# A change to a kernel

A Trainium2 kernel in raw Bass. Each change is traced through the code before it is run; then its result is given, and at the end why.

## The inputs

From the reference program:

~~~python
D_MODEL = 1024
BATCH = 1
SEQ = 1024
DEPTH = 2
DEC_BATCH = 8
DEC_SEQ = 4
PAST_LEN = 256
PAGE_SIZE = 128
N_A_LAYERS = DEPTH // 2
N_B_LAYERS = DEPTH - N_A_LAYERS
D_RNN = D_MODEL
N_LRU_BLOCKS = 8
LRU_BLOCK = D_RNN // N_LRU_BLOCKS
LRU_C = 8.0
CONV_A_WIDTH = 4
N_HEADS = 16
HEAD_DIM = D_MODEL // N_HEADS
D_FF = 3 * D_MODEL
CONV_F_WIDTH = 3
Q_BLOCK = 128
FORGET_BIAS_OFFSET = 3.0
RMS_EPS = 1e-6
kernel_name = "yoco_hawk_fox_convffn_step"
~~~

The reference program's inputs, by name, type and shape:

~~~text
x_prompt: float32 [1, 1024, 1024]
x_sample: float32 [8, 4, 1024]
cache_k: float32 [20, 128, 16, 64]
cache_v: float32 [20, 128, 16, 64]
cache_logf: float32 [20, 128, 16]
state_lru_h: float32 [1, 8, 1024]
state_lru_conv: float32 [1, 8, 3, 1024]
state_ffn_conv: float32 [2, 8, 2, 3072]
page_table: int32 [8, 2]
norm_a_g: float32 [1, 1024]
w_a_in: float32 [1, 1024, 2048]
conv_a_w: float32 [1, 4, 1024]
conv_a_b: float32 [1, 1024]
w_a_gate: float32 [1, 8, 128, 256]
b_a_gate: float32 [1, 8, 256]
lru_lambda: float32 [1, 1024]
w_a_out: float32 [1, 1024, 1024]
norm_f_g: float32 [2, 1024]
w_f_in: float32 [2, 1024, 6144]
conv_f_w: float32 [2, 3, 3072]
conv_f_b: float32 [2, 3072]
w_f_out: float32 [2, 3072, 1024]
norm_kv_g: float32 [1024]
w_kv: float32 [1024, 2064]
b_forget: float32 [16]
norm_b_g: float32 [1, 1024]
w_q: float32 [1, 1024, 1024]
w_o: float32 [1, 1024, 1024]
norm_out_g: float32 [1024]
~~~

## The kernel

This version passes the check below. Parts that the changes do not touch are left out, as marked.

~~~python
from contextlib import ExitStack
import numpy as np
import concourse.bass as bass
from concourse import mybir
F32 = mybir.dt.float32
F32R = mybir.dt.float32r
BF16 = mybir.dt.bfloat16
I32 = mybir.dt.int32
ALU = mybir.AluOpType
ACT = mybir.ActivationFunctionType
P = 128
D = 1024
KT = D // P
SEQ = 1024
DB, DS = 8, 4
NS = DB * DS
T = SEQ + NS
CH = T // 3
TAIL = SEQ - 2 * CH
NH, HD = 16, 64
NHP = NH // 2
PAST, PAGE = 256, 128
NPG = PAST // PAGE
# ... lines 24 to 27 left out
NQB = SEQ // P
# ... lines 29 to 31 left out
SCALE = HD ** -0.5
DK = PAST + NS
YCHUNKS = [(0, 384), (384, 768), (768, 1056)]
B_CONSTS = 6 + DB * NPG
UNITS = 1 + 2 * NQB
J_AOUT, J_F0 = 2 * KT, 3 * KT
def rec_job(n):
    return max(2 * n - 1, 0)
def branch_job(n):
    return min(2 * n + 2, J_AOUT - 1)
J_FG = J_F0 + FSTEPS * FJ
J_QKV = J_FG + 1
# ... lines 44 to 54 stand in the diff
        base = (nc.sbuf_base + 31) // 32 * 32
        end = [base]
        def at(name, shape, dt, offset):
            return nc.alloc_sbuf_tensor_at(name, shape, dt, offset=offset)
        def region(floats):
# ... lines 60 to 63 left out
        def sem(name):
            return ctx.enter_context(nc.semaphore(name))
        o_x7 = end[0] + 4 * (KT - 1) * T
        X = at("X", [P, KT, T], F32, region(KT * T))
        o_x = region(2 * KT * T)
        end_x = o_x + 8 * KT * T
        XH = at("XH", [P, KT, T], F32R, o_x)
        XL = at("XL", [P, KT, T], F32R, o_x + 4 * KT * T)
        o_y = region(2 * KT * T)
# ... lines 73 to 78 left out
        RS = at("RS", [P, T], F32, region(T))
# ... lines 80 to 86 left out
        rcol = at("rcol", [P, 16], F32, region(16))
# ... lines 88 to 100 left out
        XCH = at("XCH", [P, T], F32R, o); o += 4 * T
# ... lines 102 to 106 left out
        SQ = [GR[:, 0, :], GR[:, 1, :], GI[:, 0, :], GI[:, 1, :], TM[:, 0, :], TM[:, 1, :], U[:, 0, :], U[:, 1, :]]
# ... lines 108 to 126 left out
        fos = at("fos", [P, FT, DB, WF - 1], F32, o_s + 4 * 136)
        o = o_y
        QS = at("QS", [P, T], F32, o); o += 4 * T
        KS = at("KS", [P, T], F32, o); o += 4 * T
        QHL, KHH, KLL = [], [], []
        for h in range(2):
            QHL.append(at(f"QHL{h}", [P, SEQ], F32R, o)); o += 4 * SEQ
            KHH.append(at(f"KHH{h}", [P, SEQ], F32R, o)); o += 4 * SEQ
# ... lines 135 to 146 stand in the diff
        DFc = at("DFc", [P, DK], F32, o); o += 4 * DK
        SEL = at("SEL", [P, 2 * NS], F32, o); o += 8 * NS
        QD = at("QD", [P, DB, 2, DS], F32, o); o += 8 * NS
        assert o <= end_y
        CC = at("CC", [P, DB, PAST], F32, o_u)
        QXd = at("QXd", [P, DB, DB * 2 * DS + 2 * DS], F32, o_c)
        QX = QXd[:, :, :].rearrange("p a b -> p (a b)")[:, 0:2 * NS * DB].rearrange("p (b c) -> p b c", b=DB)
        DM = at("DM", [2 * NS, DK], F32, o_c + 4 * 576)
        VN = at("VN", [NS, P], F32, o_p + 8 * SEQ)
        PTD = at("PTD", [P, 3 * 2 * NS], F32, o_p + 8 * SEQ + 4 * P)
# ... lines 157 to 164 left out
        nmax = at("nmax", [P, UNITS], F32, o_t)
        lsum = at("lsum", [P, UNITS], F32, o_t + 4 * 32)
        linv = at("linv", [P, UNITS], F32, o_t + 4 * 64)
        bfg = at("bfg", [NH, 1], F32, o_t + 4 * 96)
        identB = at("identB", [P, P], BF16, o_t + 4 * 128)
        maskB = at("maskB", [P, P], BF16, o_t + 4 * 192)
        psum = ctx.enter_context(nc.psum_tensor("psum", [P, 8, 512], F32))
        def acc(slot):
# ... lines 173 to 180 stand in the diff
        w_gained, w_hi, w_ready = sem("w_gained"), sem("w_hi"), sem("w_ready")
        job_done, acc_read = sem("job_done"), sem("acc_read")
        x_hi, x_lo, sq_done, sq_sum = sem("x_hi"), sem("x_lo"), sem("sq_done"), sem("sq_sum")
        ms_done, sqrt_done, rstd_ready = sem("ms_done"), sem("sqrt_done"), sem("rstd_ready")
        gw_hi, gw_lo, lam_step = sem("gw_hi"), sem("gw_lo"), sem("lam_step")
        a_pad, a_win, a_rows, a_conv = sem("a_pad"), sem("a_win"), sem("a_rows"), sem("a_conv")
        xc_done, xc_hi, xc_lo = sem("xc_done"), sem("xc_hi"), sem("xc_lo")
        gate_mm, gate_rd = sem("gate_mm"), sem("gate_rd")
# ... lines 189 to 198 left out
        h_done, h_hi, h_lo, f_out = sem("h_done"), sem("h_hi"), sem("h_lo"), sem("f_out")
        b_const, fg_one, fg_step, fg_act = sem("b_const"), sem("fg_one"), sem("fg_step"), sem("fg_act")
        lf_ready, lf_out, nf_out = sem("lf_ready"), sem("lf_out"), sem("nf_out")
        lnt, lnx, df_mm, df_rd, qx_zero = sem("lnt"), sem("lnx"), sem("df_mm"), sem("df_rd"), sem("qx_zero")
        nf_ld, sel_ld, mask_ready = sem("nf_ld"), sem("sel_ld"), sem("mask_ready")
        logits_seen, probs_seen = sem("logits_seen"), sem("probs_seen")
        cc_ld = [sem(f"cc_ld{b}") for b in range(DB)]
        q_hi, q_lo, k_hi, k_lo, qd_done = sem("q_hi"), sem("q_lo"), sem("k_hi"), sem("k_lo"), sem("qd_done")
# ... lines 207 to 213 stand in the diff
        y_mm, y_evicted, y_squared, y_summed = sem("y_mm"), sem("y_evicted"), sem("y_squared"), sem("y_summed")
        y_col, y_root, y_rcol, y_rs = sem("y_col"), sem("y_root"), sem("y_rcol"), sem("y_rs")
        def wait(eng, s, v):
            if not isinstance(v, int) or v > 0:
                eng.wait_ge(s, v)
        def wait_apart(eng, s, v, seen):
            eng.wait_ge(s, v)
            if not isinstance(v, int):
                eng.sem_inc(seen, 1)
# ... lines 223 to 231 left out
        def load_weights(sp, src, first, per=0, step=0):
# ... lines 233 to 236 left out
        def hi_weights(act, first, per=0, step=0):
            first, per, step = fixed(first, per, step)
            if first >= J_END:
                return
            J, par, (n, gained) = first + per * step, first % 2, shape_of(first)
            if gained:
                act.wait_ge(w_gained, J - J_FG + 1)
            else:
                act.wait_ge(raw_ld[par], 16 * (first // 2 + 1 + per // 2 * step))
            wait(act, job_done, J - 1)
            nc.scalar.activation(WH[:, par, 0:n], WR[:, par, 0:n], ACT.Copy).then_inc(w_hi, 1)
        def lo_weights(dve, first, per=0, step=0):
            first, per, step = fixed(first, per, step)
            if first >= J_END:
                return
            J, par, (n, _) = first + per * step, first % 2, shape_of(first)
            dve.wait_ge(w_hi, J + 1)
            nc.vector.tensor_tensor(WL[:, par, 0:n], WR[:, par, 0:n], WH[:, par, 0:n].bitcast(F32),
                                    ALU.subtract).then_inc(w_ready, 1)
# ... lines 256 to 338 left out
        def scaled(dve, slot, out):
            return nc.vector.tensor_tensor(thirds(out), acc(slot), thirds(RS[:, :]), ALU.mult)
        block = ctx.enter_context(nc.Block())
        @block.sync
        def _(sp):
# ... lines 344 to 426 left out
            def pair(c, t):
                hp, u0, last = c + 2 * t, UNITS * c + 2 * UNITS * t, c == NHP - 1
                if c == 0:
                    keys_twice(0, 0, 0)
                sp.wait_ge(acc_read, J_QKV + 3 * c + 3 + 6 * t)
                sp.dma_start(outs["v"][hp], VS[:, :]).then_inc(v_out, 16)
                wait(sp, s_read, u0)
                sp.dma_start(NF[:, :], ins["nf"][2 * hp, :].partition_broadcast(P)).then_inc(nf_ld, 16)
                if not last:
                    load_weights(sp, ins["wqkv"][hp + 1, 1], J_QKV + 3 * c + 4, 6, t)
                sp.wait_ge(qk_done, u0 + 1)
                load_cache("cv", hp)
# ... lines 439 to 449 stand in the diff
                    load_weights(sp, ins["wqkv"][hp + 2, 0], J_QKV + 3 * c + 6, 6, t)
                if not last:
                    sp.wait_ge(acc_read, J_QKV + 3 * c + 5 + 6 * t)
                    sp.dma_start(outs["k"][hp + 1], KS[:, :]).then_inc(k_out, 16)
# ... lines 454 to 523 left out
        def _(act):
# ... lines 525 to 544 left out
            nc.scalar.activation(rcol[0:NS, 8:9], psum[0:NS, 6, 8:9], ACT.Sqrt,
                                 bias=cvec[0:NS, 0:1]).then_inc(root_ready, 1)
            act.wait_ge(rs_t, 2)
            nc.scalar.activation(RS[:, 512:SEQ], psum[:, 6, :], ACT.Copy).then_inc(rs_act, 1)
            def conv_hi(n):
                act.wait_ge(xc_done, 2 * (n + 1))
                wait(act, gate_mm, 3 * n)
                nc.scalar.activation(XCH[:, :], XC[:, n % 2, 0:T], ACT.Copy).then_inc(xc_hi, 1)
            def gate_sigmoids(n):
                if n >= 2:
                    act.wait_ge(scan_done, n - 1)
                for c in range(3):
                    act.wait_ge(gate_mm, 3 * n + c + 1)
                    for bank, out, bias in ((6, GR, 5), (7, GI, 6)):
                        nc.scalar.activation(out[:, n % 2, c * CH:(c + 1) * CH], psum[:, bank, 0:CH],
                                             ACT.Sigmoid, bias=apar[:, n, bias:bias + 1]).then_inc(gate_rd, 1)
            def gate_tanh(n):
                act.wait_ge(gate_rd, 6 * (n + 1))
                act.wait_ge(lam_step, 5)
                nc.scalar.activation(TM[:, n % 2, :], GR[:, n % 2, :], ACT.Tanh,
                                     scale=clam[:, n, 1:2]).then_inc(tanh_done, 1)
            def gate_exp(n):
                nc.scalar.activation(GR[:, n % 2, :], GR[:, n % 2, :], ACT.Exp,
                                     scale=clam[:, n, 0:1]).then_inc(a0_done, 1)
            def coefficients(n, weights=None):
                act.wait_ge(mm2_done, n + 1)
                nc.scalar.activation(GR[:, n % 2, :], GR[:, n % 2, :], ACT.Sqrt,
                                     scale=-1.0).then_inc(root_done, 1)
                if weights is not None:
                    hi_weights(act, weights)
                nc.scalar.activation(TM[:, n % 2, 0:SEQ], TM[:, n % 2, 0:SEQ], ACT.Identity,
                                     bias=cvec[:, 1:2], scale=-1.0).then_inc(a_done, 1)
                nc.scalar.activation(aS[:, n, :, 1:], TM[:, n % 2, SEQ:T].rearrange("p (b r) -> p b r", r=DS),
                                     ACT.Identity, bias=cvec[:, 1:2], scale=-1.0).then_inc(a_done, 1)
            def branch(n):
                act.wait_ge(acc_read, branch_job(n) + 1)
                nc.scalar.activation(U[:, n % 2, :], U[:, n % 2, :], ACT.Gelu_apprx_tanh).then_inc(br_gelu, 1)
            def y_split_hi(n):
                if n < KT - 1:
                    act.wait_ge(x_free, n + 1)
                else:
                    act.wait_ge(job_done, J_AOUT)
                act.wait_ge(y_done, 2 * (n + 1))
                nc.scalar.activation(YH[:, n, :], X[:, n, :], ACT.Copy).then_inc(y_hi, 1)
            hi_weights(act, 2)
            hi_weights(act, 3)
            conv_hi(0)
            for n in range(KT - 1):
                gate_sigmoids(n)
                if n == 0:
                    conv_hi(1)
                gate_tanh(n)
                if n > 0:
                    hi_weights(act, rec_job(n + 1) + 2)
                gate_exp(n)
                if n > 0:
                    conv_hi(n + 1)
                coefficients(n, branch_job(n) + 2)
                branch(n)
            for n in range(4):
                y_split_hi(n)
            gate_sigmoids(KT - 1)
            gate_tanh(KT - 1)
            gate_exp(KT - 1)
            for n in range(4, 6):
                y_split_hi(n)
            coefficients(KT - 1)
# ... lines 612 to 666 left out
            def queries_hi(c, t, h):
                act.wait_ge(acc_read, J_QKV + 3 * c + 1 + 6 * t)
                if c > 0:
                    act.wait_ge(qk_done, UNITS * (c - 1) + 1 + (h + 1) * NQB + 2 * UNITS * t)
                nc.scalar.activation(QHL[h][HALF[h], :], QS[HALF[h], 0:SEQ], ACT.Copy).then_inc(q_hi, 1)
            def keys_hi(c, t, h):
                act.wait_ge(acc_read, J_QKV + 3 * c + 2 + 6 * t)
                if c > 0:
                    act.wait_ge(qk_done, UNITS * (c - 1) + 1 + (h + 1) * NQB + 2 * UNITS * t)
# ... lines 676 to 684 stand in the diff
            def pair(c, t):
                hp, u0 = c + 2 * t, UNITS * c + 2 * UNITS * t
                def jq(r):
                    return J_QKV + 3 * c + r, 6, t
# ... lines 689 to 695 stand in the diff
                        keys_hi(c, t, 1)
                    if v == Q_SLOT and c < NHP - 1:
                        queries_hi(c + 1, t, 0)
                    if v == K_SLOT and c < NHP - 1:
                        keys_hi(c + 1, t, 0)
                    if v < UNITS:
                        rows, n = (2 * NS, DK) if v == 0 else (P, P * (UNIT_OF[v][1] + 1))
                        act.wait_ge(s_read, u0 + v + 1)
                        nc.scalar.activation(SB[0:rows, v % 2, 0:n], SB[0:rows, v % 2, 0:n], ACT.Exp,
                                             bias=nmax[0:rows, v:v + 1], scale=-1.0,
                                             accum_out=lsum[0:rows, v:v + 1]).then_inc(e_done, 1)
                    if v == 0:
# ... lines 708 to 745 stand in the diff
                hi_weights(act, J_O + d + 2)
                split_hi(act, 3, d, res_done, d + 1, gain=4)
            root(act, 3)
            ffn_layer(1)
            def y_sqrt(c):
# ... lines 751 to 754 left out
                nc.scalar.activation(rcol[:, col:col + full], bank[:, col:col + full], ACT.Sqrt,
                                     bias=cvec[:, 0:1]).then_inc(y_root, 1)
                if full < 3:
                    nc.scalar.activation(rcol[0:NS, 8:9], bank[0:NS, 8:9], ACT.Sqrt,
                                         bias=cvec[0:NS, 0:1]).then_inc(y_root, 1)
# ... lines 760 to 768 left out
        def _(pe):
            def stream_ready(p):
                return lambda k: pe.wait_ge(x_lo, KT * p + k + 1)
            def gate_chunk(n, c):
# ... lines 773 to 779 left out
                cols = slice(c * CH, (c + 1) * CH)
# ... lines 781 to 863 left out
            def pair(c, t):
                u0, last = UNITS * c + 2 * UNITS * t, c == NHP - 1
                steps = [] if last else [(r, k) for r in range(3) for k in range(KT)]
                def project():
# ... lines 868 to 870 left out
                    first = J_QKV + 3 * (c + 1) + r
                    if k == 0:
                        pe.wait_ge(w_ready, first + 1 + 6 * t)
                        pe.wait_ge(acc_read, first + 6 * t)
                    mm = k_step(k, 0, first % 2, XH, XL, KT)
                    if k == KT - 1:
                        mm.then_inc(job_done, 1)
# ... lines 878 to 888 stand in the diff
                        pe.wait_ge(s_read, u0 + v)
                    if v == 0:
                        pe.wait_ge(df_rd, 1)
                        pe.wait_ge(sel_ld, 16 * (c + 1) + 32 * t)
                        pe.wait_ge(qd_done, 4 * (c + 1) + 8 * t)
                        nc.tensor.matmul(S_ps[0:2 * NS, 0:DK], SEL[:, :], DFc[:, :], start=True, stop=False,
                                         skip_group_check=True)
                        for b in range(DB):
# ... lines 897 to 899 left out
                        nc.tensor.matmul(S_ps[0:2 * NS, PAST:DK], QD[:, :, :, :].rearrange("p b h j -> p (b h j)"),
                                         KS[:, SEQ:T], start=False, stop=True,
                                         skip_group_check=True).then_inc(qk_done, 1)
# ... lines 903 to 910 left out
                    q, n = slice(P * i, P * (i + 1)), P * (i + 1)
                    kll = KLL1_last if last and h == 1 else KLL[h]
                    for a in range(0, n, 512):
                        b = min(a + 512, n)
                        for y, part in ((KHH[h], 0), (kll, 1)):
                            nc.tensor.matmul(S_ps[:, a:b], QHL[h][:, q], y[:, a:b], start=(part == 0),
                                             stop=False, skip_group_check=True)
# ... lines 918 to 968 stand in the diff
                    if v == 0:
# ... lines 970 to 979 stand in the diff
            ffn_layer(1)
            J, par = J_END - 1, (J_END - 1) % 2
            def y_columns(c):
                pe.wait_ge(y_summed, c + 1)
                a, b = YCHUNKS[c]
                tiles = range(a // P, (b + P - 1) // P)
                for i in tiles:
                    m = min(P, b - P * i)
                    mm = nc.tensor.matmul(psum[0:m, 6 + c % 2, i:i + 1], RS[:, P * i:P * i + m], ones[:, 0:1],
                                          start=(i == tiles[0]), stop=(i == tiles[-1]), skip_group_check=True)
                mm.then_inc(y_col, 1)
            def y_spread(c):
                pe.wait_ge(y_rcol, c + 1)
                a, b = YCHUNKS[c]
                for i in range(a // P, (b + P - 1) // P):
                    m = min(P, b - P * i)
                    mm = nc.tensor.transpose(psum[:, 3 * (1 - par) + c, P * i - a:P * i - a + m],
# ... lines 997 to 1000 left out
            for c, (a, b) in enumerate(YCHUNKS):
                for k in range(FT):
                    wh, wl = WH[:, par, k * P:(k + 1) * P], WL[:, par, k * P:(k + 1) * P]
                    for w, h, part in ((wh, FYH, 0), (wh, FYL, 1), (wl, FYH, 2)):
                        mm = nc.tensor.matmul(psum[:, 3 * par + c, 0:b - a], w, h[:, k, a:b],
                                              start=(k == 0 and part == 0), stop=(k == FT - 1 and part == 2),
                                              skip_group_check=True)
# ... lines 1008 to 1017 left out
        def _(dve):
# ... lines 1019 to 1049 left out
            def rec_in(n):
                J, b = rec_job(n), n % 2
                dve.wait_ge(job_done, J + 1)
                if n >= 2:
                    dve.wait_ge(a_rows, 2 * (n - 1))
                scaled_in(dve, J % 2, RB[:, b, :], WA - 1, DS + WA - 1).then_inc(acc_read, 1)
                lo_weights(dve, J + 2)
# ... lines 1057 to 1079 left out
            def conv_lo(n):
                dve.wait_ge(xc_hi, n + 1)
                nc.vector.tensor_tensor(XCL[:, :], XC[:, n % 2, 0:T], XCH[:, :].bitcast(F32),
                                        ALU.subtract).then_inc(xc_lo, 1)
            def complement(n):
                dve.wait_ge(tanh_done, n + 1)
                dve.wait_ge(a0_done, n + 1)
                nc.vector.scalar_tensor_tensor(TM[:, n % 2, :], GR[:, n % 2, :], 1.0, TM[:, n % 2, :],
                                               ALU.add, ALU.mult).then_inc(m_done, 1)
            def minus_square(n):
                dve.wait_ge(m_done, n + 1)
                nc.vector.scalar_tensor_tensor(GR[:, n % 2, :], TM[:, n % 2, :], 2.0, TM[:, n % 2, :],
                                               ALU.subtract, ALU.mult).then_inc(mm2_done, 1)
            def i_times_xc(n):
                dve.wait_ge(gate_rd, 6 * (n + 1))
                nc.vector.tensor_tensor(GI[:, n % 2, :], GI[:, n % 2, :], XC[:, n % 2, 0:T],
                                        ALU.mult).then_inc(ix_done, 1)
            def branch_in(n):
                J = branch_job(n)
                dve.wait_ge(job_done, J + 1)
                scaled(dve, J % 2, U[:, n % 2, :]).then_inc(acc_read, 1)
                lo_weights(dve, J + 2)
            def state(n):
# ... lines 1103 to 1118 left out
            def branch_y(n):
                b = n % 2
                dve.wait_ge(br_gelu, n + 1)
                dve.wait_ge(h_dec, 2 * (n + 1))
                nc.vector.tensor_tensor(X[:, n, 0:SEQ], U[:, b, 0:SEQ], X[:, n, 0:SEQ], ALU.mult).then_inc(y_done, 1)
                nc.vector.tensor_tensor(X[:, n, SEQ:T].rearrange("p (b r) -> p b r", r=DS),
                                        U[:, b, SEQ:T].rearrange("p (b r) -> p b r", r=DS),
                                        bS[:, n, :, 1:], ALU.mult).then_inc(y_done, 1)
            def y_split_lo(n):
                dve.wait_ge(y_hi, n + 1)
                nc.vector.tensor_tensor(YL[:, n, :], X[:, n, :], YH[:, n, :].bitcast(F32),
                                        ALU.subtract).then_inc(y_lo, 1)
            rec_in(0)
            conv(0)
            rec_in(1)
            conv_lo(0)
            conv(1)
            for n in range(KT - 1):
                if n == 0:
                    conv_lo(1)
                    complement(0)
                    minus_square(0)
                else:
                    rec_in(n + 1)
                    conv(n + 1)
                    complement(n)
                    minus_square(n)
                    conv_lo(n + 1)
                i_times_xc(n)
                branch_in(n)
                state(n)
                branch_y(n)
            for n in range(4):
                y_split_lo(n)
            complement(KT - 1)
            minus_square(KT - 1)
            y_split_lo(4)
            y_split_lo(5)
            i_times_xc(KT - 1)
# ... lines 1158 to 1162 left out
            for d in range(KT):
                J = J_AOUT + d
# ... lines 1165 to 1289 left out
            def keys_lo(c, t, h):
# ... lines 1291 to 1293 left out
                if c == NHP - 1 and h == 1:
                    dve.wait_ge(q_lo, 2 * NHP)
                    dve.wait_ge(qd_done, 4 * NHP)
                kll = KLL1_last if c == NHP - 1 and h == 1 else KLL[h]
                nc.vector.tensor_tensor(kll[HALF[h], :], KS[HALF[h], 0:SEQ],
# ... lines 1299 to 1307 stand in the diff
                    decode_queries(0, 0)
                    queries_lo(0, 0, 0)
# ... lines 1310 to 1358 stand in the diff
                dve.wait_ge(o_hi, d + 1)
                nc.vector.tensor_tensor(YL[:, d, :], X[:, d, :], YH[:, d, :].bitcast(F32),
                                        ALU.subtract).then_inc(o_lo, 1)
            for d in range(KT):
                dve.wait_ge(job_done, J_O + d + 1)
                nc.vector.tensor_tensor(thirds(X[:, d, :]), acc((J_O + d) % 2), thirds(XH[:, d, :].bitcast(F32)),
                                        ALU.add).then_inc(acc_read, 1)
                lo_weights(dve, J_O + d + 2)
# ... lines 1367 to 1418 left out
    keys, t = np.arange(PAST), np.arange(PAGE)
# ... lines 1420 to 1447 left out
def kernel(x_prompt, x_sample, cache_k, cache_v, cache_logf, state_lru_h, state_lru_conv, state_ffn_conv,
# ... lines 1449 to 1496 left out
    ins = {n: nc.dram_tensor(f"in_{n}", v.shape, mybir.dt.from_np(v.dtype), kind="ExternalInput").ap()
           for n, v in arrays.items()}
    ins["nf"] = nc.dram_tensor("nf_scratch", (NH, SEQ), F32).ap()
# ... lines 1500 to 1518 left out
~~~

## The check

Each version is built for the chip and then run in the instruction-level simulator with its race detector on. The run must end, and the outputs must be finite and agree with the reference within bounds. A version can fail by a data race, a semaphore race, a deadlock, NaN or inf, wrong values, a read of memory that it has not written, or a refusal by the build. The simulator fills memory that was never written with NaN and refuses most reads of bytes that still belong to an earlier tile.

## Change 1, to the kernel above

~~~diff
--- before.py
+++ after.py
@@ -44,11 +44,12 @@
 J_O = J_QKV + 3 * NHP
 J_F1 = J_O + KT
 J_END = J_F1 + FSTEPS * FJ
-BLOCKS = [7, 0, 6, 1, 5, 2, 4, 3]
+BLOCKS = [7, 6, 1, 0, 5, 4, 3, 2]
 UNIT_OF = [None] + [(h, i) for h in range(2) for i in BLOCKS]
 SPLIT_SLOTS = [1, 7, 14]
 Q_SLOT, K_SLOT = 11, 15
-KSTEPS = [2, 1, 2] + [1] * 14 + [3, 2]
+KSTEPS = [2, 1, 1, 1, 2, 1] + [1] * 6 + [2, 1, 1, 1, 1, 2, 2]
+PVS = 1 + NQB
 def hybrid_step_kernel(nc, ins, outs):
     ctx = ExitStack()
     with ctx:
@@ -135,12 +136,12 @@
         KLL.append(at("KLL0", [P, SEQ], F32R, o)); o += 4 * SEQ
         KLL.append(at("KLL1", [P, SEQ], F32R, o_x7))
         KLL1_last = at("KLL1_last", [P, SEQ], F32R, o_y)
-        VH = at("VH", [P, NQB, P], F32R, o); o += 4 * SEQ
-        VL = at("VL", [P, NQB, P], F32R, o); o += 4 * SEQ
+        NF_last = at("NF_last", [P, SEQ], F32, o_y + 4 * T)
+        VV = at("VV", [P, NQB, 4, HD], F32R, o); o += 8 * SEQ
         SB = at("SB", [P, 2, SEQ], F32, o); o += 8 * SEQ
         o_p = o
-        PTH = [at("PTH0", [P, SEQ], F32R, o_p), at("PTH1", [P, SEQ], F32R, o_p + 12 * SEQ)]
-        PTL = [at("PTL0", [P, SEQ], F32R, o_p + 4 * SEQ), at("PTL1", [P, SEQ], F32R, o_p + 8 * SEQ)]
+        PTH = at("PTH", [P, NQB, 2, P], F32R, o_p)
+        PTL = at("PTL", [P, NQB, 2, P], F32R, o_p + 8 * SEQ)
         VS = at("VS", [P, T], F32, o_p + 12 * SEQ)
         o += 12 * SEQ + 4 * T
         NF = at("NF", [P, SEQ], F32, o); o += 4 * SEQ
@@ -173,8 +174,21 @@
             return psum[:, 3 * slot:3 * slot + 3, 0:CH]
         S_ps = psum[:, 3:5, :].rearrange("p a b -> p (a b)")
         T_ps = psum[:, 5:7, :].rearrange("p a b -> p (a b)")
+        T_alt = psum[:, 0:2, :].rearrange("p a b -> p (a b)")
         O_ps = psum[:, 7, :]
         HALF = [slice(0, HD), slice(HD, P)]
+        def t_unit(c, v):
+            return T_alt if c == NHP - 1 and v % 2 == 0 else T_ps
+        def pt_unit(buf, v):
+            return buf[:, 0:UNIT_OF[v][1] + 1, v % 2, :]
+        def t_blocks(c, v):
+            i = UNIT_OF[v][1]
+            return t_unit(c, v)[:, 0:P * (i + 1)].rearrange("p (k q) -> p k q", q=P)
+        def o_double(d):
+            return O_ps[:, 2 * P * (d % 2):2 * P * (d % 2 + 1)]
+        def out_double(d, hp):
+            h, i = UNIT_OF[2 * d + 2]
+            return X[HALF[h], hp, P * i:P * (i + 2)]
         gain_ld, ones_ld, const_ld, gw_ld = sem("gain_ld"), sem("ones_ld"), sem("const_ld"), sem("gw_ld")
         x_ld = [sem(f"x_ld{n}") for n in range(KT)]
         raw_ld = [sem("raw_ld0"), sem("raw_ld1")]
@@ -207,7 +221,7 @@
         v_t, v_hi, v_lo, vn_rd = sem("v_t"), sem("v_hi"), sem("v_lo"), sem("vn_rd")
         qk_done, s_read, e_done, rl_done = sem("qk_done"), sem("s_read"), sem("e_done"), sem("rl_done")
         p_norm, t_done, pt_hi, pt_lo = sem("p_norm"), sem("t_done"), sem("pt_hi"), sem("pt_lo")
-        pv_done, o_read = sem("pv_done"), sem("o_read")
+        pv_done, o_half, o_read = sem("pv_done"), sem("o_half"), sem("o_read")
         k_out, v_out, kh_dup, kl_dup = sem("k_out"), sem("v_out"), sem("kh_dup"), sem("kl_dup")
         o_hi, o_lo, res_done = sem("o_hi"), sem("o_lo"), sem("res_done")
         yo_done, y_out = sem("yo_done"), sem("y_out")
@@ -439,11 +453,15 @@
                 if not last:
                     sp.dma_start(SEL[:, :], ins["sel"][hp + 1]).then_inc(sel_ld, 16)
                     load_weights(sp, ins["wqkv"][hp + 1, 2], J_QKV + 3 * c + 5, 6, t)
-                    sp.wait_ge(pv_done, u0 + 1)
+                    sp.wait_ge(pv_done, PVS * c + 1 + 2 * PVS * t)
                     load_cache("ck", hp + 1)
                 keys_twice(c, t, 1)
-                sp.wait_ge(s_read, u0 + 1 + NQB)
-                sp.dma_start(NF[:, :], ins["nf"][2 * hp + 1, :].partition_broadcast(P)).then_inc(nf_ld, 16)
+                if last:
+                    sp.wait_ge(k_out, 16 * NHP)
+                else:
+                    sp.wait_ge(s_read, u0 + 1 + NQB)
+                sp.dma_start((NF_last if last else NF)[:, :],
+                             ins["nf"][2 * hp + 1, :].partition_broadcast(P)).then_inc(nf_ld, 16)
                 if c == NHP - 2:
                     load_weights(sp, ins["wo"][0], J_O)
                 elif not last:
@@ -676,9 +694,9 @@
                     act.wait_ge(kh_dup, 16 * (2 * c - 1 + h) + 64 * t)
                 nc.scalar.activation(KHH[h][HALF[h], :], KS[HALF[h], 0:SEQ], ACT.Copy).then_inc(k_hi, 1)
             def values_hi(c, t):
-                wait(act, pv_done, UNITS * c + 2 * UNITS * t)
+                wait(act, pv_done, PVS * c + 2 * PVS * t)
                 act.wait_ge(v_t, 1 + 2 * c + 4 * t)
-                nc.scalar.activation(VH[:, :, :].rearrange("p a b -> p (a b)"), T_ps[:, 0:SEQ],
+                nc.scalar.activation(VV[:, :, 1:3, :], T_ps[:, 0:SEQ].rearrange("p (a h d) -> p a h d", h=2, d=HD),
                                      ACT.Copy).then_inc(v_hi, 1)
                 act.wait_ge(v_t, 2 + 2 * c + 4 * t)
                 nc.scalar.activation(VN[:, :], O_ps[0:NS, 0:P], ACT.Copy).then_inc(vn_rd, 1)
@@ -689,7 +707,7 @@
                 if c == 0:
                     queries_hi(0, 0, 0)
                     keys_hi(0, 0, 0)
-                for v in range(UNITS + 2):
+                for v in range(UNITS + 3):
                     if v == 2:
                         queries_hi(c, t, 1)
                     if v == 3:
@@ -708,38 +726,36 @@
                         values_hi(c, t)
                     if v == 1:
                         act.wait_ge(t_done, u0 + v)
-                        nc.scalar.activation(PTD[:, 0:4 * NS], T_ps[:, 0:4 * NS], ACT.Copy)
-                        nc.scalar.activation(PTD[0:NS, 4 * NS:6 * NS], T_ps[0:NS, 4 * NS:6 * NS],
+                        T0 = t_unit(c, 0)
+                        nc.scalar.activation(PTD[:, 0:4 * NS], T0[:, 0:4 * NS], ACT.Copy)
+                        nc.scalar.activation(PTD[0:NS, 4 * NS:6 * NS], T0[0:NS, 4 * NS:6 * NS],
                                              ACT.Copy).then_inc(pt_hi, 1)
                     elif 2 <= v <= UNITS:
-                        n = P * (UNIT_OF[v - 1][1] + 1)
                         act.wait_ge(t_done, u0 + v)
-                        act.wait_ge(pv_done, u0 + max(v - 2, 1))
-                        if v == 2:
-                            act.wait_ge(v_out, 16 * (c + 1) + 32 * t)
-                        nc.scalar.activation(PTH[(v - 1) % 2][:, 0:n], T_ps[:, 0:n],
-                                             ACT.Copy).then_inc(pt_hi, 1)
-                    if v >= 2:
-                        act.wait_ge(pv_done, u0 + v - 1)
-                        if v == 2:
-                            for h in range(2):
-                                rows = slice(HD * h, HD * (h + 1))
-                                o_d = O_ps[rows, 0:2 * NS].rearrange("p (b h j) -> p b h j", h=2, j=DS)
-                                last_ = nc.scalar.activation(
-                                    X[rows, hp, SEQ:T].rearrange("p (b j) -> p b j", j=DS),
-                                    o_d[:, :, h, :], ACT.Copy)
-                            last_.then_inc(o_read, 1)
-                        else:
-                            h, i = UNIT_OF[v - 2]
-                            nc.scalar.activation(X[HD * h:HD * (h + 1), hp, P * i:P * (i + 1)],
-                                                 O_ps[0:HD, 0:P], ACT.Copy).then_inc(o_read, 1)
+                        if v >= 4 and v % 2 == 0:
+                            act.wait_ge(pv_done, PVS * c + v // 2 + 2 * PVS * t)
+                        nc.scalar.activation(pt_unit(PTH, v - 1), t_blocks(c, v - 1), ACT.Copy).then_inc(pt_hi, 1)
+                    if v == 3:
+                        act.wait_ge(pv_done, PVS * c + 1 + 2 * PVS * t)
+                        for h in range(2):
+                            o_d = O_ps[HALF[h], 0:2 * NS].rearrange("p (b h j) -> p b h j", h=2, j=DS)
+                            last_ = nc.scalar.activation(X[HALF[h], hp, SEQ:T].rearrange("p (b j) -> p b j", j=DS),
+                                                         o_d[:, :, h, :], ACT.Copy)
+                        last_.then_inc(o_half, 1)
+                    elif v >= 5 and v % 2:
+                        d = (v - 5) // 2
+                        h = UNIT_OF[2 * d + 2][0]
+                        act.wait_ge(pv_done, PVS * c + d + 2 + 2 * PVS * t)
+                        nc.scalar.activation(out_double(d, hp), o_double(d)[HALF[1 - h], :],
+                                             ACT.Copy).then_inc(o_half, 1)
                     if v in SPLIT_SLOTS and c < NHP - 1:
                         hi_weights(act, *jq(4 + SPLIT_SLOTS.index(v)))
             over_pairs(act, pair)
             hi_weights(act, J_O + 1)
             act.wait_ge(k_out, 16 * NHP)
             act.wait_ge(v_out, 16 * NHP)
-            act.wait_ge(o_read, UNITS * NHP)
+            act.wait_ge(o_half, PVS * NHP)
+            act.wait_ge(o_read, NQB * NHP)
             for d in range(KT):
                 nc.scalar.activation(YH[:, d, :], X[:, d, :], ACT.Copy).then_inc(o_hi, 1)
             for d in range(KT):
@@ -878,11 +894,12 @@
                 def values():
                     pe.wait_ge(acc_read, J_QKV + 3 * c + 3 + 6 * t)
                     wait(pe, pt_lo, (UNITS - 1) * (c + 2 * t))
-                    wait(pe, o_read, u0)
                     for kb in range(NQB):
                         mm = nc.tensor.transpose(T_ps[:, P * kb:P * (kb + 1)], VS[:, P * kb:P * (kb + 1)],
                                                  ident[:, :])
                     mm.then_inc(v_t, 1)
+                    wait(pe, o_half, PVS * c + 2 * PVS * t)
+                    wait(pe, o_read, NQB * c + 2 * NQB * t)
                     nc.tensor.transpose(O_ps[0:NS, 0:P], VS[:, SEQ:T], ident[:, :]).then_inc(v_t, 1)
                 def logits(v):
                     if v > 0 or c > 0:
@@ -918,51 +935,72 @@
                     nc.tensor.matmul(S_ps[:, n - P:n], identB[:, :], maskB[:, :], start=False, stop=True,
                                      skip_group_check=True).then_inc(qk_done, 1)
                 def turn(v):
+                    to = t_unit(c, v)
+                    if v == (1 if last else 0):
+                        pe.wait_ge(v_lo, c + 1 + 2 * t)
                     if v == 0:
-                        pe.wait_ge(v_lo, c + 1 + 2 * t)
                         wait_apart(pe, p_norm, u0 + v + 1, probs_seen)
                         for g in range(2):
-                            nc.tensor.transpose(T_ps[:, 2 * NS * g:2 * NS * (g + 1)],
+                            nc.tensor.transpose(to[:, 2 * NS * g:2 * NS * (g + 1)],
                                                 SB[0:2 * NS, 0, PAGE * g:PAGE * (g + 1)],
                                                 ident[0:2 * NS, 0:2 * NS])
-                        nc.tensor.transpose(T_ps[0:NS, 4 * NS:6 * NS], SB[0:2 * NS, 0, PAST:DK],
+                        nc.tensor.transpose(to[0:NS, 4 * NS:6 * NS], SB[0:2 * NS, 0, PAST:DK],
                                             ident[0:2 * NS, 0:2 * NS]).then_inc(t_done, 1)
                         return
-                    if v == 1:
+                    other = v - 2 if last else v - 1
+                    if other == 0:
                         pe.wait_ge(pt_hi, u0 + 1)
-                    else:
-                        pe.wait_ge(pt_lo, (UNITS - 1) * c + v - 1 + 2 * (UNITS - 1) * t)
+                    elif other > 0:
+                        pe.wait_ge(pt_lo, (UNITS - 1) * c + other + 2 * (UNITS - 1) * t)
                     pe.wait_ge(p_norm, u0 + v + 1)
                     for kb in range(UNIT_OF[v][1] + 1):
-                        mm = nc.tensor.transpose(T_ps[:, P * kb:P * (kb + 1)],
+                        mm = nc.tensor.transpose(to[:, P * kb:P * (kb + 1)],
                                                  SB[:, v % 2, P * kb:P * (kb + 1)], ident[:, :])
                     mm.then_inc(t_done, 1)
-                def product(v):
-                    if v == 0:
-                        pe.wait_ge(pt_hi, u0 + 1)
-                        pe.wait_ge(vn_rd, c + 1 + 2 * t)
-                        nc.tensor.matmul(O_ps[:, 0:2 * NS], VN[:, :], PTD[0:NS, 4 * NS:6 * NS],
-                                         start=True, stop=False, skip_group_check=True)
-                        for b in range(DB):
-                            pe.wait_ge(cc_ld[b], 32 * (2 * c + 2) + 128 * t)
-                            for g in range(NPG):
-                                cols = slice(2 * NS * g + 2 * DS * b, 2 * NS * g + 2 * DS * (b + 1))
-                                mm = nc.tensor.matmul(O_ps[:, 2 * DS * b:2 * DS * (b + 1)],
-                                                      CC[:, b, PAGE * g:PAGE * (g + 1)], PTD[:, cols],
-                                                      start=False, stop=(b == DB - 1 and g == NPG - 1),
-                                                      skip_group_check=True)
-                        mm.then_inc(pv_done, 1)
-                        return
+                def decode_product():
+                    pe.wait_ge(pt_hi, u0 + 1)
+                    pe.wait_ge(vn_rd, c + 1 + 2 * t)
+                    nc.tensor.matmul(O_ps[:, 0:2 * NS], VN[:, :], PTD[0:NS, 4 * NS:6 * NS],
+                                     start=True, stop=False, skip_group_check=True)
+                    for b in range(DB):
+                        pe.wait_ge(cc_ld[b], 32 * (2 * c + 2) + 128 * t)
+                        for g in range(NPG):
+                            cols = slice(2 * NS * g + 2 * DS * b, 2 * NS * g + 2 * DS * (b + 1))
+                            mm = nc.tensor.matmul(O_ps[:, 2 * DS * b:2 * DS * (b + 1)],
+                                                  CC[:, b, PAGE * g:PAGE * (g + 1)], PTD[:, cols],
+                                                  start=False, stop=(b == DB - 1 and g == NPG - 1),
+                                                  skip_group_check=True)
+                    mm.then_inc(pv_done, 1)
+                def product(d):
+                    v = 2 * d + 2
                     h, i = UNIT_OF[v]
                     pe.wait_ge(pt_lo, (UNITS - 1) * c + v + 2 * (UNITS - 1) * t)
-                    pe.wait_ge(o_read, u0 + v)
-                    cols = slice(HD * h, HD * (h + 1))
-                    for kb in range(i + 1):
-                        keys = slice(P * kb, P * (kb + 1))
-                        for x, y, part in ((VH, PTH, 0), (VH, PTL, 1), (VL, PTH, 2)):
-                            mm = nc.tensor.matmul(O_ps[0:HD, 0:P], x[:, kb, cols], y[v % 2][:, keys],
-                                                  start=(kb == 0 and part == 0), stop=(kb == i and part == 2))
+                    if d == 0:
+                        pe.wait_ge(o_half, PVS * c + 1 + 2 * PVS * t)
+                    wait(pe, o_read, NQB * c + d + 2 * NQB * t if c or d else 0)
+                    for kb in range(i + 2):
+                        b = 0 if kb <= i else 1
+                        vv = VV[:, kb, 2 * h:2 * h + 2, :].rearrange("p a d -> p (a d)")
+                        for y, part in ((PTH, 0), (PTL, 1)):
+                            mm = nc.tensor.matmul(o_double(d)[:, P * b:2 * P], vv,
+                                                  y[:, kb, b:2, :].rearrange("p a q -> p (a q)"),
+                                                  start=(kb == 0 and part == 0), stop=(kb == i + 1 and part == 1),
+                                                  skip_group_check=True)
                     mm.then_inc(pv_done, 1)
+                if last:
+                    logits(0)
+                    values()
+                    logits(1)
+                    for v in range(1, UNITS + 2):
+                        if v + 1 < UNITS:
+                            logits(v + 1)
+                        if v == 2:
+                            decode_product()
+                        if v <= UNITS:
+                            turn(v - 1)
+                        if v >= 4 and v % 2 == 0:
+                            product((v - 4) // 2)
+                    return
                 for v in range(UNITS + 2):
                     if v < UNITS:
                         logits(v)
@@ -970,10 +1008,12 @@
                         values()
                     for _ in range(KSTEPS[v]):
                         project()
+                    if v == 2:
+                        decode_product()
+                    elif v >= 4 and v % 2 == 0:
+                        product((v - 4) // 2)
                     if 1 <= v <= UNITS:
                         turn(v - 1)
-                    if v >= 2:
-                        product(v - 2)
             over_pairs(pe, pair)
             for d in range(KT):
                 job(pe, J_O + d, 0, 0, YH, YL, before_k=(lambda k: pe.wait_ge(o_lo, k + 1)) if d == 0 else None)
@@ -1299,9 +1339,13 @@
                                         KHH[h][HALF[h], :].bitcast(F32), ALU.subtract).then_inc(k_lo, 1)
             def values_lo(c, t):
                 dve.wait_ge(v_hi, c + 1 + 2 * t)
-                nc.vector.tensor_tensor(VL[:, :, :].rearrange("p a b -> p (a b)"), T_ps[:, 0:SEQ],
-                                        VH[:, :, :].rearrange("p a b -> p (a b)").bitcast(F32), ALU.subtract
-                                        ).then_inc(v_lo, 1)
+                nc.vector.tensor_tensor(VV[:, :, 0:4:3, :], T_ps[:, 0:SEQ].rearrange("p (a h d) -> p a h d", h=2, d=HD),
+                                        VV[:, :, 1:3, :].bitcast(F32), ALU.subtract).then_inc(v_lo, 1)
+            def add_halves(c, t, d):
+                h = UNIT_OF[2 * d + 2][0]
+                x = out_double(d, c + 2 * t)
+                dve.wait_ge(o_half, PVS * c + d + 2 + 2 * PVS * t)
+                nc.vector.tensor_tensor(x, o_double(d)[HALF[h], :], x, ALU.add).then_inc(o_read, 1)
             def pair(c, t):
                 hp, u0 = c + 2 * t, UNITS * c + 2 * UNITS * t
                 if c == 0:
@@ -1310,49 +1354,76 @@
                     keys_lo(0, 0, 0)
                 else:
                     v_in(c, t)
-                for v in range(UNITS + 1):
-                    if v < UNITS:
-                        rows, n = (2 * NS, DK) if v == 0 else (P, P * (UNIT_OF[v][1] + 1))
-                        wait(dve, t_done, u0 + max(v - 1, 0))
-                        if v in (1, 1 + NQB):
-                            dve.wait_ge(nf_ld, 16 * (2 * c + 1 + (v > 1)) + 64 * t)
-                        wait_apart(dve, qk_done, u0 + v + 1, logits_seen)
-                        nc.vector.tensor_tensor_reduce(
-                            SB[0:rows, v % 2, 0:n], S_ps[0:rows, 0:n], DM[:, :] if v == 0 else NF[:, 0:n],
-                            -SCALE, 3.0e38, ALU.add, ALU.min, nmax[0:rows, v:v + 1]).then_inc(s_read, 1)
-                    if v - 1 in SPLIT_SLOTS and c < NHP - 1:
-                        lo_weights(dve, J_QKV + 3 * c + 4 + SPLIT_SLOTS.index(v - 1), 6, t)
-                    if v == 5 and c < NHP - 1:
-                        dve.wait_ge(job_done, J_QKV + 3 * c + 4 + 6 * t)
-                        scaled(dve, 0, QS[:, :]).then_inc(acc_read, 1)
-                    if v == 13 and c < NHP - 1:
-                        dve.wait_ge(job_done, J_QKV + 3 * c + 5 + 6 * t)
-                        dve.wait_ge(k_out, 16 * (c + 1) + 32 * t)
-                        scaled(dve, 0, KS[:, :]).then_inc(acc_read, 1)
-                    if v < UNITS:
-                        dve.wait_ge(e_done, u0 + v + 1)
-                        nc.vector.reciprocal(linv[0:rows, v:v + 1], lsum[0:rows, v:v + 1]).then_inc(rl_done, 1)
-                        dve.wait_ge(rl_done, u0 + v + 1)
-                        nc.vector.tensor_scalar(SB[0:rows, v % 2, 0:n], SB[0:rows, v % 2, 0:n],
-                                                linv[0:rows, v:v + 1], None, ALU.mult).then_inc(p_norm, 1)
-                    if v == 0:
-                        values_lo(c, t)
-                    if v >= 2:
-                        m = P * (UNIT_OF[v - 1][1] + 1)
-                        dve.wait_ge(pt_hi, u0 + v)
-                        dve.wait_ge(pv_done, u0 + max(v - 2, 1))
-                        nc.vector.tensor_tensor(PTL[(v - 1) % 2][:, 0:m], T_ps[:, 0:m],
-                                                PTH[(v - 1) % 2][:, 0:m].bitcast(F32), ALU.subtract
-                                                ).then_inc(pt_lo, 1)
+                    add_halves(c - 1, t, NQB - 1)
+                def maximum(v):
+                    rows, n = (2 * NS, DK) if v == 0 else (P, P * (UNIT_OF[v][1] + 1))
+                    bias = DM if v == 0 else NF_last if c == NHP - 1 and v > NQB else NF
+                    wait(dve, t_done, u0 + max(v - 1, 0))
+                    if v in (1, 1 + NQB):
+                        dve.wait_ge(nf_ld, 16 * (2 * c + 1 + (v > 1)) + 64 * t)
+                    wait_apart(dve, qk_done, u0 + v + 1, logits_seen)
+                    nc.vector.tensor_tensor_reduce(
+                        SB[0:rows, v % 2, 0:n], S_ps[0:rows, 0:n], bias[0:rows, 0:n],
+                        -SCALE, 3.0e38, ALU.add, ALU.min, nmax[0:rows, v:v + 1]).then_inc(s_read, 1)
+                def normalise(v):
+                    rows, n = (2 * NS, DK) if v == 0 else (P, P * (UNIT_OF[v][1] + 1))
+                    dve.wait_ge(e_done, u0 + v + 1)
+                    nc.vector.reciprocal(linv[0:rows, v:v + 1], lsum[0:rows, v:v + 1]).then_inc(rl_done, 1)
+                    dve.wait_ge(rl_done, u0 + v + 1)
+                    nc.vector.tensor_scalar(SB[0:rows, v % 2, 0:n], SB[0:rows, v % 2, 0:n],
+                                            linv[0:rows, v:v + 1], None, ALU.mult).then_inc(p_norm, 1)
+                def probs_lo(v):
+                    if v == 1:
+                        dve.wait_ge(v_out, 16 * (c + 1) + 32 * t)
+                    dve.wait_ge(pt_hi, u0 + v + 1)
+                    nc.vector.tensor_tensor(pt_unit(PTL, v), t_blocks(c, v), pt_unit(PTH, v).bitcast(F32),
+                                            ALU.subtract).then_inc(pt_lo, 1)
+                def spread(v):
                     if v == 2:
                         queries_lo(c, t, 1)
                     if v == 3:
                         keys_lo(c, t, 1)
-                    if v == Q_SLOT and c < NHP - 1:
+                if c == NHP - 1:
+                    for v in range(UNITS + 4):
+                        if v < UNITS:
+                            maximum(v)
+                        if v == 1:
+                            values_lo(c, t)
+                        if v >= 6 and v % 2 == 0:
+                            add_halves(c, t, (v - 6) // 2)
+                        if 1 <= v <= UNITS:
+                            normalise(v - 1)
+                        if 3 <= v <= UNITS + 1:
+                            probs_lo(v - 2)
+                        spread(v)
+                    return
+                for v in range(UNITS + 1):
+                    if v < UNITS:
+                        maximum(v)
+                    if v >= 6 and v % 2 == 0:
+                        add_halves(c, t, (v - 6) // 2)
+                    if v - 1 in SPLIT_SLOTS:
+                        lo_weights(dve, J_QKV + 3 * c + 4 + SPLIT_SLOTS.index(v - 1), 6, t)
+                    if v == 5:
+                        dve.wait_ge(job_done, J_QKV + 3 * c + 4 + 6 * t)
+                        scaled(dve, 0, QS[:, :]).then_inc(acc_read, 1)
+                    if v < UNITS:
+                        normalise(v)
+                    if v == 12:
+                        dve.wait_ge(job_done, J_QKV + 3 * c + 5 + 6 * t)
+                        dve.wait_ge(k_out, 16 * (c + 1) + 32 * t)
+                        scaled(dve, 0, KS[:, :]).then_inc(acc_read, 1)
+                    if v == 0:
+                        values_lo(c, t)
+                    if v >= 2:
+                        probs_lo(v - 1)
+                    spread(v)
+                    if v == Q_SLOT:
                         queries_lo(c + 1, t, 0)
                         decode_queries(c + 1, t)
-                    if v == K_SLOT and c < NHP - 1:
+                    if v == K_SLOT:
                         keys_lo(c + 1, t, 0)
+                add_halves(c, t, NQB - 2)
             over_pairs(dve, pair)
             lo_weights(dve, J_O + 1)
             for d in range(KT):
~~~

### Trace

1. The hunks in order.
- Tables: BLOCKS becomes [7,6,1,0,5,4,3,2]; KSTEPS is respread; PVS = 9.
- Layout: NF_last at o_y+4T; VV replaces VH and VL; PTH and PTL each become [P,8,2,P].
- Helpers: t_unit (T_alt on banks 0-1), o_double (halves of bank 7), out_double. New semaphore o_half.
- SP: pv_done recounted; last pair's second NF load goes to NF_last after k_out.
- ACT: values_hi, 20 slots, PTH copies, half copies from O_ps, final waits.
- PE: values waits, turn, decode_product, product per pair of units, separate last-pair order.
- DVE: values_lo, add_halves, maximum/normalise/probs_lo, v_out wait moved here, KS slot 13→12.

2. Tables. KSTEPS has 6+6+7 = 19 entries, sum 8+6+10 = 24. Running sums: 8 after slot 5, 16 after slot 12, 24 after slot 18. DVE takes QS at v=5 and KS at v=12, the slots in which those jobs end. The K job starts at slot 6 and needs the K weights, whose lo part DVE makes at v=2. The V job starts at 13 after KS's acc_read at DVE v=12; its weights are split at ACT 7, DVE 8. No circle: each need is met in an earlier or equal slot, ahead of the waiting instruction.

3. Layout. PTH covers o_p to +8192 bytes, PTL +8192 to +16384. VN is at +8192 (512 bytes), PTD at +8704 (768 bytes), VS from +12288. Sizes stay: VV is 8*SEQ like VH plus VL. Does PTL destroy VN, PTD or VS early? Unit 1's PTL (parity 1, kb 0) covers bytes 512 to 1023 of PTL, on PTD. probs_lo(1) waits `pt_hi, u0 + v + 1`, which follows turn(1); both PE orders put decode_product before turn(1). The Trainium skill's TensorE page says matmuls start and complete in program order, so PTD has been read. VS is covered by the moved `dve.wait_ge(v_out, 16 * (c + 1) + 32 * t)` and by the transposes ahead of turn(1).

4. Can the next v_in overwrite PTL bytes still read? v_in's body is left out; its VS data needs the V job, which ends at PE slot 18 before product(7). product(7) takes units 15 and 16, blocks 3 and 2, kb 0..3: the first 4096 bytes of PTL, ending exactly at VS. Products that use kb≥4 end with product(6) at slot 16, ahead of the V job's last step. The new block order closes this. VN and PTD of the next pair follow values_hi's `wait(act, pv_done, PVS * c + ...)`, all nine products.

5. Counts per pair. pv_done: decode plus d=0..7 = 9. o_half: v=3, then odd 5..19 = 9. o_read: 8. Non-last DVE: even v 6..16 gives d=0..5, then 6 after the loop, 7 at the next pair's start. Last: v=6..20 gives 0..7. Final waits 9*8 and 8*8 fit.

6. PTH reuse. ACT v=4 writes unit 3 over unit 1 and waits pv_done 9c+2, product(0). v=6 waits +3, product(1), which read units 3 and 4. v=16 waits +8, product(6). Odd slots follow on ACT's queue. PTL writes come after pt_hi, so they inherit the order.

7. Does the non-last order deadlock? Slot 4: product(0) needs pt_lo of unit 2, made at DVE v=3 from turn(2) at PE 3. ACT v=4 needs turn(3) and product(0), both at PE 4. Slot 6: product(1) needs add_halves(0), at DVE 6 after maximum(6); logits(6) precedes it on PE, and ACT v=5 gave o_half. Slot 18: product(7) needs add 6 and pt_lo 16, available after DVE v=17. Next pair's add 7 needs ACT v=19, which needs only product(7). It runs out cleanly.

8. Last pair. PE: logits(0), values, logits(1), then logits(v+1) and turn(v-1). logits(2) needs maximum(1), which needs logits(1) and the pair's first `nf_ld` count. turn(0) needs normalise(0), DVE v=1 after values_lo; ACT's values_hi precedes it. maximum(v) needs turn(v-2), issued one trip earlier. At v=4, product(0) needs probs_lo(2) at DVE 4, from turn(2) at PE 3. At v=18, product(7) needs add 6 and probs_lo(16), both DVE 18. No cycle.

9. Banks there. turn(0) writes T_alt in accumulator 0; values already waited for the V job's acc_read. turn(1) on T_ps waits v_lo; turn(2) waits pt_hi 1; turn(3) waits pt_lo 1. Logits use 3-4, T_ps 5-6, output 7. On bank 7, ACT copies, then DVE adds after o_half, then PE after o_read. The Trainium skill's PSUM page names same-bank access by two engines as the error; the chain serialises all three.

10. Arithmetic. VV slots are lo0, hi0, hi1, lo1. For h=0 the 128 output rows are [lo,hi], for h=1 [hi,lo]; ACT copies HALF[1-h] and DVE adds HALF[h], giving (hi+lo)·(PTH+PTL). Parity 0 holds the even unit, block i; parity 1 block i+1. For d=1 (blocks 1,0): kb 0 writes 256 columns with start, kb 1 only columns 128-255. out_double starts at P*i. All probability blocks read were written.

11. Operand legality. `VV[:, :, 0:4:3, :]` selects 0 and 3, three free dims of 8, 2, 64, against a matching PSUM view; add_halves has one PSUM input. The ACT copy crosses partition halves, from PSUM to SBUF.

12. NF_last sits on KS columns 0..1023, not on SEQ:T, which decode logits read. k_out covers the output DMA. Keys readers: the DMA follows keys_twice(c,t,1), whose body is left out but which copies the h=1 hi and lo keys, made from KS by keys_hi and keys_lo. keys_lo at DVE v=3 also follows maximum(1), which took the first nf_ld count, so two loads do not mix. Readers wait `nf_ld` 16*16 at v=9. YH overwrites it only after all o_read.

13. Weighing: the riskiest new access is product(7) reading PTL beside the next VS write; blocks 3 and 2 end at kb 3, so they stay clear. The NF_last load rests partly on unseen keys_twice. No failing step was found, so a pass is forecast.

Verdict before the run: it passes the check (chance of passing: 84 in 100).

### Result

The version passed the check. It also gave the right result on a Trainium2 chip.

## Why change 1 passed

A near version failed with a data race:

~~~text
PsumBankConflict: PSUM bank conflict (core 0): PE WRITE(psum) and the earlier DVE READ(psum) both use PSUM bank 7, partitions 0-31, and nothing orders them: the earlier instruction is DVE instruction #665 and engine PE is only synchronized with DVE instructions through #662.
Prior Instruction I-20599 : DVE TensorTensor wait:S[o_half]>=2 out=[dt.float32@X_49_set+768:[[8448, 64], [1, 256]]] in=[dt.float32@psum_set+3584:[[4096, 64], [1, 256]], dt.float32@X_49_set+768:[[8448, 64], [1, 256]]] op=AluOpType.add  update:S[o_read]++1
[cut]
~~~

From that version to this one (the hunks that bear on the fault; 4 others are left out):

~~~diff
--- before.py
+++ after.py
@@ -904,10 +895,10 @@
                     pe.wait_ge(acc_read, J_QKV + 3 * c + 3 + 6 * t)
                     wait(pe, pt_lo, (UNITS - 1) * (c + 2 * t))
-                    wait(pe, o_half, PVS * c + 2 * PVS * t)
-                    wait(pe, o_read, NQB * c + 2 * NQB * t - 1 if c else 0)
                     for kb in range(NQB):
                         mm = nc.tensor.transpose(T_ps[:, P * kb:P * (kb + 1)], VS[:, P * kb:P * (kb + 1)],
                                                  ident[:, :])
                     mm.then_inc(v_t, 1)
+                    wait(pe, o_half, PVS * c + 2 * PVS * t)
+                    wait(pe, o_read, NQB * c + 2 * NQB * t)
                     nc.tensor.transpose(O_ps[0:NS, 0:P], VS[:, SEQ:T], ident[:, :]).then_inc(v_t, 1)
                 def logits(v):
@@ -987,5 +978,5 @@
                     if d == 0:
                         pe.wait_ge(o_half, PVS * c + 1 + 2 * PVS * t)
-                    wait(pe, o_read, NQB * c + d - 1 + 2 * NQB * t if c or d > 1 else 0)
+                    wait(pe, o_read, NQB * c + d + 2 * NQB * t if c or d else 0)
                     for kb in range(i + 2):
                         b = 0 if kb <= i else 1
@@ -1369,4 +1355,5 @@
                 else:
                     v_in(c, t)
+                    add_halves(c - 1, t, NQB - 1)
                 def maximum(v):
                     rows, n = (2 * NS, DK) if v == 0 else (P, P * (UNIT_OF[v][1] + 1))
@@ -1401,6 +1388,4 @@
                         if v < UNITS:
                             maximum(v)
-                        if v == 0:
-                            add_halves(c - 1, t, NQB - 1)
                         if v == 1:
                             values_lo(c, t)
@@ -1416,6 +1401,4 @@
                     if v < UNITS:
                         maximum(v)
-                    if v == 0 and c > 0:
-                        add_halves(c - 1, t, NQB - 1)
                     if v >= 6 and v % 2 == 0:
                         add_halves(c, t, (v - 6) // 2)
~~~

The easiest break is PSUM bank 7, `O_ps`. PE writes one half of it through `o_double(d)` while ACT and DVE still read the other half for the product before. The halves are disjoint in columns but share bank and partitions. The rule is in the message and on the Trainium skill's PSUM page: guard by bank and quadrant, not by address.

The passing `product(d)` has `wait(pe, o_read, NQB * c + d + 2 * NQB * t if c or d else 0)`, so all d earlier DVE adds are finished. The add itself waits `o_half`, so ACT's copy is finished too.

The near version waited for `NQB * c + d - 1`, and in the pair with c = 0 not at all at d = 1. Its message names a DVE add with `o_half>=2` at `psum_set+3584`: bank 7, first half, so `add_halves(0, 0, 0)`, against a PE write in bank 7. PE was synchronised only up to an earlier DVE instruction. The PE instruction is not named; likely it is product(1), writing the other half.

The same looseness, `- 1`, stood in `values()`; the passing version asks for all adds of the earlier pairs there, and `add_halves(c - 1, t, NQB - 1)` moves before the slot loop. That those two edits were needed is not shown by a run.

The trace in hindsight. The forecast was right. Step 9 decided it: output bank 7 is serialised by ACT copy, DVE add, then PE after `o_read`; step 5's counts carry it. Step 8's numbers hold: at v=18 `add_halves` takes (18-6)//2 = 6 and `probs_lo(v - 2)` takes unit 16. Step 12 rested on the left-out body of `keys_twice`, and step 4 on that of `v_in`; the passing run settles both doubts for the simulator, and the chip gave the right result.

To carry over. When one PSUM bank is split into two column halves on the same partitions for double buffering, check that each PE write waits for the other engines' reads of both halves, not only of the half it overwrites.
